# A change to a kernel

A Trainium2 kernel in raw Bass. Each change is traced through the code before it is run; then its result is given, and at the end why.

## The inputs

From the reference program:

~~~python
D_MODEL = 2048
BATCH = 1
SEQ = 256
DEPTH = 2
N_MIXERS = 2
N_LAYERS_A = (DEPTH + 1) // 2
N_LAYERS_B = DEPTH // 2
DSA_PATTERNS = ((128, 1), (512, 4), (2048, 16))
DSA_GROUPS = len(DSA_PATTERNS)
DSA_HEADS = 16
DSA_HEAD_DIM = 128
DSA_WIDTH = DSA_HEADS * DSA_HEAD_DIM
DSA_BLOCK = 128
DSA_IN = 3 * DSA_GROUPS * DSA_WIDTH + DSA_WIDTH
MLA_HEADS = 16
MLA_Q_RANK = 512
MLA_KV_RANK = 512
MLA_NOPE = 128
MLA_ROPE = 64
MLA_V = 128
MLA_WIDTH = MLA_HEADS * MLA_V
MLA_IN = MLA_Q_RANK + MLA_KV_RANK + MLA_ROPE + MLA_WIDTH
MLA_QBLOCK = 128
ROPE_THETA = 10000.0
RMS_EPS = 1e-6
LN_EPS = 1e-5
DEEPNORM_ALPHA = (2 * DEPTH) ** 0.25
DEEPNORM_BETA = (8 * DEPTH) ** -0.25
D_MIX = D_MODEL
GLA_W = D_MIX // 4
GDN_W = D_MIX // 4
DIFF_W = D_MIX // 2
GLA_HEADS = 4
GLA_DV = GLA_W // GLA_HEADS
GLA_DK = GLA_DV // 2
GLA_RANK = 16
GLA_TAU = 16.0
GDN_HEADS = 4
GDN_D = GDN_W // GDN_HEADS
CONV_K = 4
DIFF_HEADS = 4
DIFF_DV = DIFF_W // DIFF_HEADS
DIFF_D = DIFF_DV // 2
CHUNK = 64
def setup_inputs(seed=0):
    out = dict(first_inputs(seed))
    for name, value in second_inputs(seed + 1).items():
        if name != "x":
            out[name + "_2"] = value
    return out
def setup_inputs(seed=0):
    import zlib
    import numpy as np
    out = dict(_drawn_inputs(seed))
    spreads = {}
    factors = {'mla_q_norm': 8.0,
     'mla_kv_norm': 8.0,
     'ln_g': 3.44,
     'norm_w_2': 3.26,
     'b_ada_2': 3.564,
     'gla_b_lr_2': 8.0,
     'gla_norm_w_2': 8.0,
     'gdn_norm_w_2': 6.493,
     'diff_q_norm_w_2': 8.0,
     'diff_k_norm_w_2': 8.0,
     'diff_norm_w_2': 7.683}
    for name, (base, spread) in spreads.items():
        noise = np.random.default_rng([zlib.crc32(name.encode()), seed]).standard_normal(out[name].shape)
        drawn = base * np.exp(spread * noise) if base else spread * noise
        out[name] = __import__('jax').numpy.asarray(drawn.astype(out[name].dtype))
    for name, factor in factors.items():
        out[name] = (out[name] * factor).astype(out[name].dtype)
    return out
~~~

## The kernel

This version passes the check below. Parts that the changes do not touch are left out, as marked.

~~~python
from contextlib import ExitStack
import concourse.bass as bass
import numpy as np
from concourse import mybir
F32 = mybir.dt.float32
F32R = mybir.dt.float32r
I32 = mybir.dt.int32
ALU = mybir.AluOpType
ACT = mybir.ActivationFunctionType
AX_X = mybir.AxisListType.X
P = 128
D = 2048
KT = D // P
T = 2
BW = 512
# ... lines 16 to 90 left out
AT_GDN = (38, 62)
AT_UW, AT_STEPS, AT_LEVELS = 15, 16, 4
AT_GLA = 78
AT_DIFF = (94, 114)
AT_TICKS = (99, 120)
AT_SPREAD = 105
# ... lines 97 to 147 left out
    def sync(self):
        self.eng.wait_ge(self.sem, self.n)
# ... lines 150 to 153 left out
def program(nc, io, out):
    with ExitStack() as ctx:
        def sb(name, cols, dt=F32):
            return ctx.enter_context(nc.sbuf_tensor(name, [P, cols], dt))
        def sem(name):
            return ctx.enter_context(nc.semaphore(name))
# ... lines 160 to 177 left out
        small = sb("small", 512)
# ... lines 179 to 182 left out
        AR = sb("arena", ARENA)
# ... lines 184 to 196 left out
        TP = [ctx.enter_context(nc.psum_tensor(f"turn{a}", [P, BW], F32)) for a in range(2)]
        SP = ctx.enter_context(nc.psum_tensor("scores", [P, BW], F32))
        PV = ctx.enter_context(nc.psum_tensor("attended", [P, BW], F32))
# ... lines 200 to 226 left out
        dve_self, act_self, pool_self, pe_self = sem("dve_self"), sem("act_self"), sem("pool_self"), sem("pe_self")
# ... lines 228 to 235 left out
        affined, gate_spread, gate_copied = sem("affined"), sem("gate_spread"), sem("gate_copied")
# ... lines 237 to 240 left out
        def S(name):
            if name not in named:
                named[name] = sem(name)
            return named[name]
# ... lines 245 to 302 left out
        LAY = HEADS_END + D
# ... lines 304 to 315 left out
        WT = quad(HEADS_END - 512)
        ST = [take(256, a).rearrange("p (h n) -> p h n", h=2) for a in (1536, 1792)]
        VNEW = [take(256, 2048).rearrange("p (h n) -> p h n", h=2), GB[:, 0:2, :]]
        OS2 = WT
# ... lines 320 to 343 left out
        OG = take(1024, LAY + 1024).rearrange("p (a n) -> p a n", a=8)
# ... lines 345 to 350 left out
        GT = take(D, CT0)
# ... lines 352 to 442 left out
        def _(pe):
# ... lines 444 to 582 left out
            def attend(n, par, vals):
# ... lines 584 to 586 left out
                mm(PV[:, 0:w], PTS[:, par, 0:128], vals(0), start=True, stop=True)
                mm(PV[:, w:2 * w], PTS[:, par, 128:256], vals(0), start=True, stop=False)
                mm(PV[:, w:2 * w], PTS[:, par, 256:384], vals(1), start=False, stop=True).then_inc(attended, 1)
# ... lines 590 to 596 left out
            def attend_pair(m, h, vals):
# ... lines 598 to 600 left out
                mm(PV[:, 0:256], PTS[:, h, 0:128], vals(0), start=True, stop=True)
                mm(PV[:, 256:512], PTS[:, h, 128:256], vals(0), start=True, stop=False)
                mm(PV[:, 256:512], PTS[:, h, 256:384], vals(1), start=False, stop=True).then_inc(S("diff_attended"), 1)
# ... lines 604 to 614 left out
            def windows():
# ... lines 616 to 621 left out
                for i in range(DSA_ITERS):
                    for g in range(GROUPS):
                        a, B = 3 * i + g, group_base(i, g)
                        for src, what, at, done in ((QN, 0, Q_TURN, q_turned), (KN, 2, K_TURN, k_turned)):
                            yield B + at
# ... lines 627 to 638 left out
                            summed(B + at, 4 * a)
                        for k in range(6):
                            yield B + TICKS + 2 * k
# ... lines 642 to 652 left out
                            if k >= 4:
                                summed(B + TICKS + 2 * k, 4 * a + 4)
# ... lines 655 to 806 left out
            def gates(l):
# ... lines 808 to 834 left out
                for q in range(2):
                    for t in range(T):
                        ins = mm(PV[:, 4 * q + 2 * t:4 * q + 2 * t + 2], LA[:, t, q * P:(q + 1) * P], CST[:, K_CHI:K_CHI + 2],
                                 start=True, stop=True)
                ins.then_inc(S("gla_sums"), 1)
            def mixers(l):
                def natural(hp, j):
                    tiles(TP[0], lambda o, a: nc.tensor.transpose(
                        o, CT[:, 4 * j + 2 * hp + a // 2, (a % 2) * P:(a % 2 + 1) * P], IDENT), done="gdn_turned")
# ... lines 844 to 853 left out
                for hp in range(2):
                    u, B = 2 * l + hp, AT_GDN[hp]
                    yield B
                    pe.wait_ge(S("gdn_natural"), 3 * u + 3)
                    pe.wait_ge(S("gdn_scaled"), u + 1)
                    if hp == 1:
                        pe.wait_ge(S("gdn_out_copied"), u)
                    for src, bank in ((QS, TP[0]), (KS, TP[1]), (QE, SP)):
                        tiles(bank, lambda o, a: nc.tensor.transpose(o, src[:, a, :], IDENT))
                    tiles(PV, lambda o, a: mm(o, GB[:, a, :], TRI, start=True, stop=True), done="gdn_scaled_turned")
                    yield B + 1
# ... lines 865 to 867 left out
                    yield B + 3
                    pe.wait_ge(S("gdn_c"), u * 6 + 1)
                    tiles(TP[0], lambda o, a: nc.tensor.transpose(o, CL[:, a, :], IDENT), done="gdn_g")
                    for k in range(1, 6):
                        yield B + AT_LEVELS + 2 * (k - 1)
# ... lines 873 to 875 left out
                        yield B + AT_LEVELS + 2 * (k - 1) + 1
# ... lines 877 to 879 left out
                    yield B + AT_UW
# ... lines 881 to 884 left out
                    for n in range(4):
                        t, cc = n // 2, n % 2
                        old, new = ST[n % 2], ST[(n + 1) % 2]
                        if n == 0:
                            yield B + AT_STEPS
                            pe.wait_ge(S("gdn_u"), u + 1)
                            pe.wait_ge(S("gdn_w"), u + 1)
                        else:
                            yield B + AT_STEPS + 2 * n - 1
# ... lines 894 to 897 left out
                            for h in range(2):
                                a = 2 * h + t
                                mm(PV[:, a * P:(a + 1) * P], QEZ[cc][:, a, :], old[:, h, :], start=False, stop=False,
                                   skip_group_check=True)
                            if hp == 0:
# ... lines 903 to 905 left out
                            yield B + AT_STEPS + 2 * n
# ... lines 907 to 912 left out
                        for h in range(2):
                            a = 2 * h + t
                            ins = mm(PV[:, a * P:(a + 1) * P], QK[:, a, :], vals[h], start=n == 0 and h == 0, stop=n == 3,
                                     skip_group_check=True)
                        if hp == 1 and n < 2:
                            yield AT_GLA + 1 + 2 * n
# ... lines 919 to 924 left out
                    ins.then_inc(S("gdn_out"), 1)
                yield AT_GLA + 9
# ... lines 927 to 933 left out
                yield AT_GLA + 10
                pe.wait_ge(S("gla_keys"), l + 1)
                pe.wait_ge(S("gdn_out_copied"), 2 * l + 2)
                for n in range(3):
                    t, cc = n // 2, n % 2
                    if n == 2:
                        yield AT_GLA + 12
                        pe.wait_ge(S("gla_state"), 3 * l + 1)
                    for q in range(2):
                        ins = mm((SP, PV, SP)[n][:, q * 256:(q + 1) * 256], KTZ[:, cc, t, q * P:(q + 1) * P],
                                 GV[:, t, q * 256:(q + 1) * 256], start=True, stop=True)
                    ins.then_inc(S("gla_dstate"), 1)
                yield AT_GLA + 14
# ... lines 947 to 958 left out
                ins.then_inc(S("gla_out"), 1)
                for p in range(2):
                    d = 2 * (2 * l + p)
                    for q, x in enumerate((AQ, AK)):
                        yield (AT_DIFF[p], AT_TICKS[p] - 1)[q]
                        if q == 0:
                            if p == 0:
                                pe.wait_ge(S("gla_out_copied"), l + 1)
                            else:
                                pe.wait_ge(gate_copied, 4 * l + 4)
# ... lines 969 to 990 left out
                    if p == 0:
                        for q in range(4):
                            yield AT_SPREAD + q
                            if q > 1:
                                pe.wait_ge(gate_copied, 4 * l + q - 1)
# ... lines 996 to 998 left out
                            ins.then_inc(gate_spread, 1)
# ... lines 1000 to 1071 left out
        def _(act):
# ... lines 1073 to 1076 left out
            def round_half(c, q, n=BW):
# ... lines 1078 to 1088 left out
                A(hi[:, 2 * q:2 * q + 2, 0:n], RAW[:, c % 4, 2 * q:2 * q + 2, 0:n], ACT.Copy).then_inc(hi_made, 1)
            def round_narrow(c, n):
                act.wait_ge(raw_loaded[c % 4], 16 * (c // 4) + 16)
                act.wait_ge(half_used, 4 + 2 * (c - lag(c)) + 2)
                A(WH[:, c % 2].rearrange("p k n -> p (k n)")[:, 0:KT * n], RAW[:, c % 4].rearrange("p k n -> p (k n)")[:, 0:KT * n],
                  ACT.Copy).then_inc(hi_made, 2)
            roots = iter(range(100))
            def root(a):
                act.wait_ge(rt_arg, next(roots) + 1)
                A(a, a, ACT.Sqrt).then_inc(rt_made, 1)
            def hi_part(i, base, src):
                t, g = PARTS[i]
                A(XTH[:, 4 * g:4 * g + 4, t * P:(t + 1) * P], src.rearrange("p (k s) -> p k s", k=4), ACT.Copy).then_inc(turn_hi, 1)
            def hi_in(g):
                for t in range(T):
                    act.wait_ge(turned, 2 * g + t + 1)
                    A(XTH[:, 4 * g:4 * g + 4, t * P:(t + 1) * P], TP[t][:, :].rearrange("p (k s) -> p k s", k=4),
                      ACT.Copy).then_inc(turn_hi, 1)
# ... lines 1107 to 1117 left out
            def copy_pt(n, par):
                act.wait_ge(p_turned, 2 + n + 1)
                act.wait_ge(attended, n + 1)
                A(PTS[:, par, :], TP[0][:, 0:384], ACT.Copy).then_inc(pt_copied, 1)
            def block_done(c):
                act.wait_ge(half_used, 4 + 2 * c + 2)
            def evac(dst, par, t, **kw):
                return A(dst, PJ[par][t][:, 0:dst.shape[-1]], kw.pop("func", ACT.Copy), **kw)
            def windows():
                for i in range(DSA_ITERS):
                    for g in range(GROUPS):
                        a, B = 3 * i + g, group_base(i, g)
                        for dst, at, src, done in ((QT, Q_TURN, q_turned, qt_copied), (KTT, K_TURN, k_turned, kt_copied)):
                            yield B + at
                            act.wait_ge(src, 1 + a + 1)
                            own(A(dst[:, 0:2, :], TP[0][:, :].rearrange("p (h s) -> p h s", h=2), ACT.Copy))
                            A(dst[:, 2:4, :], TP[1][:, :].rearrange("p (h s) -> p h s", h=2), ACT.Copy).then_inc(done, 1)
                        for k in range(5):
                            yield B + TICKS + 2 * k
# ... lines 1137 to 1141 left out
            def y_turns():
                last = group_base(DSA_ITERS - 1, 2)
                for g in range(4):
                    for t in range(T):
                        yield last + Y_TURNS[2 * g + t]
                        act.wait_ge(turned, 8 + 2 * g + t + 1)
                        A(XTH[:, 4 * g:4 * g + 4, t * P:(t + 1) * P],
                          TP[t if g == 3 else 1][:, :].rearrange("p (k s) -> p k s", k=4), ACT.Copy).then_inc(turn_hi, 1)
# ... lines 1150 to 1166 left out
            for h in range(DSA_HALVES + 32):
# ... lines 1168 to 1177 left out
                if h == 11:
                    act.wait_ge(rows_turned, 1)
                    A(ADC, TP[0][:, 0:P], ACT.Copy).then_inc(S("ada_rows"), 1)
# ... lines 1181 to 1196 left out
            root(small[:, 16:17])
# ... lines 1198 to 1207 left out
            root(small[:, 17:18])
            for i in range(4, 8):
                hi_x(i)
            def rank_squares(q):
# ... lines 1212 to 1217 left out
                root(small[:, 16:32])
            def heads():
                for g, slot in enumerate(AT_RANKS):
# ... lines 1221 to 1223 left out
                    for t in range(T):
                        act.wait_ge(turned, 24 + 2 * g + t + 1)
                        A(CTH[:, 4 * g:4 * g + 4, t * P:(t + 1) * P], TP[t][:, :].rearrange("p (k s) -> p k s", k=4),
                          ACT.Copy).then_inc(turn_hi, 1)
                    if g == 0:
                        yield AT_KP[1]
                        act.wait_ge(kp_turned, 1)
                        A(KPT[:, :], TP[0][:, 0:256], ACT.Copy).then_inc(kp_copied, 1)
                for i in range(4):
                    for r in range(2):
# ... lines 1234 to 1236 left out
                        own(A(MQT[:, 2 * r:2 * r + 2, :], TP[0][:, :].rearrange("p (h s) -> p h s", h=2), ACT.Copy))
                        A(MKT[:, 2 * r:2 * r + 2, :], TP[1][:, :].rearrange("p (h s) -> p h s", h=2), ACT.Copy)\
# ... lines 1239 to 1246 left out
            def mla_turns():
                for g in range(4):
                    for t in range(T):
                        yield (76, 77, 78, 79, 81, 82, 98, 98)[2 * g + t]
                        act.wait_ge(turned, 28 + 2 * g + t + 1)
                        A(XTH[:, 4 * g:4 * g + 4, t * P:(t + 1) * P],
                          TP[t if g == 3 else 1][:, :].rearrange("p (k s) -> p k s", k=4), ACT.Copy).then_inc(turn_hi, 1)
            def mla_evac(slot):
# ... lines 1255 to 1269 left out
                if slot == NARROW + 1:
                    own(A(KPX[0:64, :], PJ[b % 2][0][0:64, 0:256], ACT.Copy))
                for t in range(T):
# ... lines 1273 to 1280 left out
                    else:
                        src = PJ[b % 2][t][:, :].rearrange("p (h n) -> p h n", h=2)
                        own(A(MKN[:, r, t, :].rearrange("p (h n) -> p h n", h=2), src[:, :, 0:128], ACT.Copy))
                        own(A(MVN[:, r, t, :].rearrange("p (h n) -> p h n", h=2), src[:, :, 128:256], ACT.Copy))
# ... lines 1285 to 1310 left out
            def diag(t):
                act.wait_ge(S("rms_made"), t + 1)
                A(DIAG[:, t, :], IDENT, ACT.Copy, scale=small[:, 34 + t:35 + t]).then_inc(S("diag_made"), 1)
# ... lines 1314 to 1328 left out
            def hi_exact(i):
                t, g = PARTS[i]
                ks, tok = slice(4 * g, 4 * g + 4), slice(t * P, (t + 1) * P)
                A(XTH[:, ks, tok], XE[:, ks, tok], ACT.Copy).then_inc(turn_hi, 1)
# ... lines 1333 to 1335 left out
            root(small[:, 16:17])
            for q in range(4):
                square_x(0, q)
            root(small[:, 18:19])
            diag(0)
            affine(0, 0)
            root(small[:, 17:18])
# ... lines 1343 to 1346 left out
            root(small[:, 19:20])
# ... lines 1348 to 1355 left out
            def gates(l):
                yield AT_DQ
                act.wait_ge(S("dq_turned"), l + 1)
                for a in range(2):
                    own(A(DT[:, 2 * a:2 * a + 2, 3:259], TP[a][:, :].rearrange("p (j s) -> p j s", j=2), ACT.Copy))
                own.sync()
                act.sem_inc(S("conv_src"), 1)
                yield AT_GATES
                act.wait_ge(S("gdn_abs"), l + 1)
                own(A(GS[:, 16:24], GS[:, 16:24], ACT.Exp))
                own(A(GS[:, 24:32], GS[:, 24:32], ACT.Exp))
                own(A(EA, ALG, ACT.Exp))
                own.sync()
                A(GS[:, 16:24], GS[:, 16:24], ACT.Ln, bias=1.0).then_inc(S("gdn_exps"), 1)
                yield AT_GATES + 2
                act.wait_ge(S("gdn_sums"), l + 1)
                A(E32, SP[:, 0:32], ACT.Exp).then_inc(S("gdn_sum_exps"), 1)
                yield AT_GATES + 3
                act.wait_ge(S("gla_abs"), l + 1)
                own(A(GA[1], GA[1], ACT.Exp))
                own.sync()
                A(GA[1], GA[1], ACT.Ln, bias=1.0).then_inc(S("gla_ln"), 1)
                yield AT_DECAY + 5
                act.wait_ge(S("gla_sums"), l + 1)
                tn = "p (t n) -> p t n"
                own(A(EB, TP[0][:, :].rearrange(tn, t=T), ACT.Exp))
                own(A(EN, TP[0][:, :].rearrange(tn, t=T), ACT.Exp, scale=-1.0))
                own(A(ET, TP[1][:, :].rearrange(tn, t=T), ACT.Exp))
                A(GS[:, 96:104], PV[:, 0:8], ACT.Exp).then_inc(S("gla_exps"), 1)
                yield AT_DECAY + 6
                act.wait_ge(S("lam_sums"), l + 1)
                A(EL, EL, ACT.Exp).then_inc(S("lam_exp"), 1)
            def mixers(l):
                def natural(u, j):
# ... lines 1390 to 1395 stand in the diff
                    A(CT[:, 4 * j:4 * j + 4, :], CT[:, 4 * j:4 * j + 4, :], ACT.Silu).then_inc(S("gdn_silu"), 1)
                    yield AT_NATURAL[j]
                    if j == 2:
                        act.wait_ge(S("convolved"), 3 * l + 3)
                    natural(2 * l, j)
                    if j == 1:
                        yield AT_NATURAL[j] + 2
                        root(small[:, 16:32])
                for hp in range(2):
                    u, B = 2 * l + hp, AT_GDN[hp]
                    yield B
                    act.wait_ge(S("gdn_scaled_turned"), u + 1)
                    own(A(QST, TP[0][:, :].rearrange("p (a n) -> p a n", a=4), ACT.Copy))
                    own(A(KST, TP[1][:, :].rearrange("p (a n) -> p a n", a=4), ACT.Copy))
                    own.sync()
                    act.sem_inc(S("gdn_turned_copied"), 1)
                    act.wait_ge(S("gdn_spans"), u + 1)
                    own(A(LOW, LOW, ACT.Exp, scale=-1.0))
                    A(QK, QK, ACT.Exp).then_inc(S("gdn_spans_exp"), 1)
                    for k in range(1, 6):
                        yield B + AT_LEVELS + 2 * (k - 1)
                        if hp == 1 and k == 1:
                            root(small[:, 16:32])
                        act.wait_ge(S("gdn_g"), u * 6 + k + 1)
                        A(GTT, TP[0][:, :].rearrange("p (a n) -> p a n", a=4), ACT.Copy).then_inc(S("gdn_g_copied"), 1)
                    yield B + AT_UW
                    act.wait_ge(S("gdn_uw"), u + 1)
                    A(WT, TP[1][:, :].rearrange("p (a n) -> p a n", a=4), ACT.Copy).then_inc(S("gdn_w"), 1)
                    if hp == 0:
                        for j in range(3):
                            yield B + AT_STEPS + 2 * j + 1
# ... lines 1427 to 1446 stand in the diff
                        dst = (DQT, DKT)[q][p]
                        own(A(dst[:, 0:2, :], TP[0][:, :].rearrange("p (h s) -> p h s", h=2), ACT.Copy))
                        A(dst[:, 2:4, :], TP[1][:, :].rearrange("p (h s) -> p h s", h=2), ACT.Copy)\
                            .then_inc(S("diff_copied"), 1)
                    n0 = 64 + l * 8 + p * 4
                    m0 = 2 * (2 * l + p)
                    for k in range(7):
                        yield AT_TICKS[p] + k
                        if k in (3, 5):
                            h = k // 5
                            act.wait_ge(S("diff_prob_turned"), m0 + h + 1)
                            if m0 + h > 1:
                                act.wait_ge(S("diff_attended"), m0 + h - 1)
                            A(PTS[:, h, :], TP[0][:, 0:384], ACT.Copy).then_inc(S("diff_prob_copied"), 1)
                        if k < 4:
                            exps(n0 + k, k % 2, lambda t: NM[:, 0, k, t:t + 1], lambda t: LS[:, 0, k, t:t + 1], pair=m0 + k // 2)
                        if k in (4, 6):
                            h = k // 6
                            act.wait_ge(S("diff_attended"), m0 + h + 1)
                            if 2 * l + p > 0:
                                act.wait_ge(S("y_ready"), 2 * l + p)
# ... lines 1468 to 1475 stand in the diff
                        root(small[:, 16:32])
                    for t in range(T):
                        act.wait_ge(turned, 44 + 16 * l + 2 * g + t + 1)
                        A(XTH[:, 4 * g:4 * g + 4, t * P:(t + 1) * P], TP[t][:, :].rearrange("p (k s) -> p k s", k=4),
                          ACT.Copy).then_inc(turn_hi, 1)
            for l in range(LAYERS):
                c0 = C_LAYERS + l * LAYER_CHUNKS
                p0 = B_LAYERS % 2
                def evac_in(b):
                    block_done(c0 + (4 * b if b else 3))
                    par = (p0 + b) % 2
                    if b == 1:
                        own(A(LRT[0:32, :], PJ[par][0][0:32, 0:256], ACT.Copy))
                    if b == 8:
                        act.wait_ge(S("gdn_turned"), 6 * l + 6)
                    if b == 11:
                        act.wait_ge(S("gla_scaled"), l + 1)
                        act.wait_ge(S("gla_keys"), l + 1)
                    if b == 12:
                        act.wait_ge(S("gla_keys"), l + 1)
                    if b == 13:
                        act.wait_ge(S("gla_out"), l + 1)
                    if b == 14:
                        act.wait_ge(S("gla_out_read"), l + 1)
                    for t in range(T):
                        if b == 1:
                            continue
                        if b == 0:
                            own(evac(DQN[:, t, :], par, t))
                        elif b <= 3:
                            own(A(DT[:, 4 * (b - 1) + 2 * t:4 * (b - 1) + 2 * t + 2, 3:259],
                                  PJ[par][t][:, :].rearrange("p (j s) -> p j s", j=2), ACT.Copy))
                        elif b in (6, 7, 11, 15):
# ... lines 1509 to 1546 left out
                if l + 1 < LAYERS:
# ... lines 1548 to 1552 left out
                    root(small[:, 18:19])
# ... lines 1554 to 1562 left out
                    root(small[:, 19:20])
# ... lines 1564 to 1571 left out
        def _(dve):
# ... lines 1573 to 1690 left out
            def windows():
                for i in range(DSA_ITERS):
                    for g in range(GROUPS):
                        a, B = 3 * i + g, group_base(i, g)
                        for k in range(6):
                            yield B + TICKS + 2 * k
# ... lines 1697 to 1701 left out
                            if k >= 2:
                                h = k - 2
                                dve.wait_ge(attended, 2 + 4 * a + h + 1)
                                pv = PV[:, 0:256].rearrange("p (t n) -> p t n", t=T)
# ... lines 1706 to 1717 left out
                    yield B + 9
# ... lines 1719 to 1875 left out
            def heads():
# ... lines 1877 to 1910 left out
                for i in range(4):
# ... lines 1912 to 1931 left out
                    for k in range(6):
# ... lines 1933 to 1936 left out
                        if k >= 2:
# ... lines 1938 to 1943 left out
                            for t in range(T):
                                y = Y[:, t, i * BW + h * P:i * BW + h * P + P]
                                own(V.scalar_tensor_tensor(out=y, in0=PV[:, t * P:(t + 1) * P], scalar=RL[:, h, t:t + 1],
# ... lines 1947 to 2040 left out
            def quad_ps(bank):
                return bank[:, :].rearrange("p (a n) -> p a n", a=4)
# ... lines 2043 to 2094 left out
            def mixers(l):
# ... lines 2096 to 2121 left out
                def flat(x, hp):
                    return x[:, 2 * hp:2 * hp + 2, :].rearrange("p h t -> p (h t)")
                def norm_qk(hp):
                    root_take(SUM, RT)
                    own(V.scalar_tensor_tensor(out=QS, in0=QS, scalar=HD ** -0.5, in1=bcast(RT[:, 0:4], P, 2),
                                               op0=ALU.mult, op1=ALU.mult))
                    own(V.tensor_tensor(KS, KS, bcast(RT[:, 4:8], P, 2), ALU.mult))
                def scale_qk(hp):
                    own.sync()
                    own(V.tensor_tensor(QE, QS, bcast(flat(EG, hp), P, 2), ALU.mult))
                    own(V.tensor_copy(GB, bcast(flat(G8, hp), P, 2)))
                    own.sync()
                    dve.sem_inc(S("gdn_scaled"), 1)
                for j in range(2):
                    for k in range(4):
                        yield AT_CONV + 8 * j + k
                        conv(j, k)
                        if j == 1 and k == 2:
                            lambdas()
                yield AT_NATURAL[1] + 1
                dve.wait_ge(S("gdn_natural"), 6 * l + 2)
                squares(QS, SUM[:, 0:4], D4)
                squares(KS, SUM[:, 4:8], D4)
                own.sync()
                root_arg(1.0, RMS_EPS, SUM)
                yield AT_CONV + 16
                conv(2, 0)
                yield AT_CONV + 17
                conv(2, 1)
                norm_qk(0)
                yield AT_CONV + 18
                conv(2, 2)
                yield AT_CONV + 19
                conv(2, 3)
# ... lines 2156 to 2161 stand in the diff
                def out_norm_end(hp):
                    dve.wait_ge(S("gates_made"), 4 * l + 1)
                    for t in range(T):
                        y = Y[:, t, 512 + hp * 256:512 + (hp + 1) * 256].rearrange("p (h n) -> p h n", h=2)
                        own(V.tensor_tensor(y, y, OS2.rearrange("p (h t) n -> p h t n", t=2)[:, :, t, :], ALU.mult))
                    own.sync()
                def values(u, n):
                    dve.wait_ge(S("gdn_ws"), u * 3 + n)
                    cc, t = n % 2, n // 2
                    for h in range(2):
                        own(V.scalar_tensor_tensor(out=VNEW[n % 2][:, h, :], in0=TP[1][:, h * P:(h + 1) * P],
                                                   scalar=CST[:, K_CHI + 2 + cc:K_CHI + 3 + cc],
                                                   in1=UZ[cc][:, 2 * h + t, :], op0=ALU.mult, op1=ALU.add))
                    own.sync()
                    dve.sem_inc(S("gdn_values"), 1)
                def state(u, n):
                    dve.wait_ge(S("gdn_dstate"), u * 3 + n + 1)
                    cc, t, hp = n % 2, n // 2, u % 2
                    for h in range(2):
                        o, ds = ST[(n + 1) % 2][:, h, :], SP[:, h * P:(h + 1) * P]
                        if n == 0:
                            own(V.tensor_copy(o, ds))
                        else:
                            own(V.scalar_tensor_tensor(out=o, in0=ST[n % 2][:, h, :], scalar=CD[:, cc, 2 * hp + h, t:t + 1],
                                                       in1=ds, op0=ALU.mult, op1=ALU.add))
                    own.sync()
                    dve.sem_inc(S("gdn_state"), 1)
                def diff_squares(p, x, q, t):
                    if t == 0:
                        dve.wait_ge(S("diff_in"), 6 * l + 3 * p + q + 1)
                    squares(x[p][:, t, :].rearrange("p (h n) -> p h n", h=4), DSUM[:, 8 * q + 4 * t:8 * q + 4 * t + 4], D4)
                def diff_scaled(p, x, q, part):
                    v8 = x[p].rearrange("p t (h n) -> p (t h) n", h=4)
# ... lines 2195 to 2205 left out
                for hp in range(2):
                    u, B = 2 * l + hp, AT_GDN[hp]
                    yield B
                    dve.wait_ge(S("gdn_scaled_turned"), u + 1)
                    for a in range(4):
                        gc = GC[:, 2 * hp + a // 2, a % 2:a % 2 + 1]
                        row = PV[:, a * P:(a + 1) * P]
# ... lines 2213 to 2218 left out
                    yield B + 1
                    for n in range(2):
                        own(V.tensor_tensor(QEZ[n], quad_ps(SP), bcast(COL[:, n, :], 4, 1), ALU.mult))
                    own(V.tensor_tensor(KTL, KS, bcast(flat(ET8, hp), P, 2), ALU.mult))
                    own(V.tensor_tensor(KBG, KS, bcast(flat(BEG, hp), P, 2), ALU.mult))
                    yield B + 2
                    dve.wait_ge(S("gdn_spans_exp"), u + 1)
                    dve.wait_ge(S("gdn_products"), u + 1)
                    for a in range(4):
                        own(V.scalar_tensor_tensor(out=LOW[:, a, :], in0=TP[0][:, a * P:(a + 1) * P],
                                                   scalar=BET[:, 2 * hp + a // 2, a % 2:a % 2 + 1], in1=LOW[:, a, :],
                                                   op0=ALU.mult, op1=ALU.mult))
                    own(V.tensor_tensor(QK, quad_ps(TP[1]), QK, ALU.mult))
# ... lines 2232 to 2238 left out
                    yield B + 3
                    dve.wait_ge(S("gdn_g"), u * 6 + 1)
                    own(V.scalar_tensor_tensor(out=TIT, in0=quad_ps(TP[0]), scalar=-1.0, in1=bcast(IDENT, 4, 1),
# ... lines 2242 to 2245 left out
                    if hp == 1:
                        out_norm_root(0)
                    for k in range(1, 6):
                        yield B + AT_LEVELS + 2 * (k - 1)
                        if k == 1:
                            dve.wait_ge(S("gdn_natural"), 3 * u + 3)
                            own(V.tensor_tensor(VB, VB, bcast(flat(BET, hp), P, 2), ALU.mult))
# ... lines 2253 to 2257 left out
                        yield B + AT_LEVELS + 2 * (k - 1) + 1
                        dve.wait_ge(S("gdn_z"), u * 5 + k)
                        own(V.tensor_tensor(TI, TI, quad_ps(TP[1]), ALU.subtract))
                        own(V.tensor_tensor(TIT, TIT, quad_ps(SP), ALU.subtract))
                        own.sync()
                        dve.sem_inc(S("gdn_t"), 1)
                        if hp == 1:
                            if k == 1:
                                root_take(SUM, RT)
                            elif k == 2:
                                scaled(OS2, OS2, RT[:, 0:4], DNW)
# ... lines 2269 to 2271 left out
                                diff_squares(0, AQ, 0, k - 4)
                    yield B + AT_UW
                    dve.wait_ge(S("gdn_uw"), u + 1)
                    for n in range(2):
                        own(V.tensor_scalar(UZ[n], quad_ps(TP[0]), CST[:, K_CHI + n:K_CHI + n + 1], None, ALU.mult))
                    own.sync()
                    dve.sem_inc(S("gdn_u"), 1)
                    yield B + AT_STEPS
                    state(u, 0)
                    if hp == 1:
                        dve.wait_ge(S("gla_in"), 2 * l + 2)
                        q, k = GQK[:, :, 0:256], GQK[:, :, 256:512]
                        own(V.scalar_tensor_tensor(out=GQE.rearrange(tn, t=T), in0=EB, scalar=64 ** -0.5, in1=q,
                                                   op0=ALU.mult, op1=ALU.mult))
                        own(V.tensor_tensor(GKE.rearrange(tn, t=T), k, EN, ALU.mult))
                        own.sync()
                        dve.sem_inc(S("gla_scaled"), 1)
                    for n in range(1, 4):
                        yield B + AT_STEPS + 2 * n - 1
                        values(u, n)
                        yield B + AT_STEPS + 2 * n
                        if n < 3:
                            state(u, n)
                            if hp == 0:
                                dve.wait_ge(S("gdn_natural"), 6 * l + 3 + n)
                                squares((QS, KS)[n - 1], SUM[:, 4 * n - 4:4 * n], D4)
                                if n == 2:
                                    own.sync()
                                    root_arg(1.0, RMS_EPS, SUM)
                            else:
                                diff_squares(0, AK, 1, n - 1)
                                if n == 2:
                                    own.sync()
# ... lines 2305 to 2314 stand in the diff
                    else:
                        root_take(DSUM, DRT)
                        out_norm_root(1)
                yield AT_GLA + 7
                dve.wait_ge(S("gla_turned_copied"), 2 * l + 2)
                for n in range(2):
                    own(V.tensor_tensor(GQZ[n], GQT, bcast(COL[:, n, :], 4, 1), ALU.mult))
                    own(V.tensor_scalar(GKZ[n], GKT, CST[:, K_CHI + n:K_CHI + n + 1], None, ALU.mult))
                own.sync()
                dve.sem_inc(S("gla_masked"), 1)
                yield AT_GLA + 8
                root_take(SUM, RT)
                scaled(OS2, OS2, RT[:, 0:4], DNW)
                yield AT_GLA + 9
                out_norm_end(1)
                for n in range(2):
                    own(V.scalar_tensor_tensor(out=KTZ[:, n], in0=GQK[:, :, 256:512], scalar=CST[:, K_CHI + n:K_CHI + n + 1],
                                               in1=ET, op0=ALU.mult, op1=ALU.mult))
                own.sync()
                dve.sem_inc(S("gla_keys"), 1)
                own(V.memset(SBD, 0.0))
                own.sync()
                yield AT_GLA + 10
                for n in range(3):
                    if n > 0:
                        yield AT_GLA + 10 + n
                    dve.wait_ge(S("gla_dstate"), 3 * l + n + 1)
                    for q2 in range(2):
                        for hf in range(2):
                            rows, cols = slice(64 * hf, 64 * hf + 64), slice(P * hf, P * hf + P)
                            o = SBD[rows, n, q2, cols]
                            ds = (SP, PV, SP)[n][rows, q2 * 256 + P * hf:q2 * 256 + P * hf + P]
                            if n == 0:
                                own(V.tensor_copy(o, ds))
                            else:
                                own(V.scalar_tensor_tensor(out=o, in0=SBD[rows, n - 1, q2, cols],
                                                           scalar=DEC[rows, q2, n:n + 1], in1=ds, op0=ALU.mult, op1=ALU.add))
                    own.sync()
                    dve.sem_inc(S("gla_state"), 1)
                    if n > 0:
                        diff_scaled(0, AQ, 0, n - 1)
                    else:
                        dve.wait_ge(S("gla_att"), l + 1)
                        for q2 in range(2):
                            own(V.tensor_tensor(ATT[:, 4 * q2:4 * q2 + 4, :], quad_ps(TP[q2]), bcast(TRI, 4, 1), ALU.mult))
                        own.sync()
                        dve.sem_inc(S("gla_att_masked"), 1)
                yield AT_GLA + 13
# ... lines 2363 to 2374 stand in the diff
                yield AT_GLA + 16
                diff_scaled(0, AK, 1, 0)
                yield AT_GLA + 17
                diff_scaled(0, AK, 1, 1)
                for t in range(T):
                    yield AT_GLA + 18 + t
                    diff_scaled(0, AK, 1, 2 + t)
                def gla_end(part):
                    if part == 0:
                        root_take(SUM, RT)
                        scaled(OG, OG, RT[:, 0:8], GNW)
                    else:
                        dve.wait_ge(S("gates_made"), 4 * l + 2)
                        for t in range(T):
                            y = Y[:, t, 0:512].rearrange("p (h n) -> p h n", h=4)
                            own(V.tensor_tensor(y, y, OG[:, 4 * t:4 * t + 4, :], ALU.mult))
                        own.sync()
                        dve.sem_inc(S("gla_out_read"), 1)
                def join(m, h):
                    e, o = 2 * h, 2 * h + 1
                    dve.wait_ge(exped, 2 + 64 + 2 * m + 2)
                    own(V.reciprocal(RL[:, e:o + 1, :], LS[:, 0, e:o + 1, :]))
                    own.sync()
                    own(V.tensor_scalar(RL[:, o, :], RL[:, o, :], NLAM, None, ALU.mult))
                    own.sync()
                    if m > 1:
                        dve.wait_ge(S("diff_prob_turned"), m - 1)
                    for t, cols in enumerate((slice(0, 128), slice(128, 384))):
                        own(V.tensor_scalar(PD[:, h, cols], PR[:, 1, cols], RL[:, o, t:t + 1], None, ALU.mult))
                    for t, cols in enumerate((slice(0, 128), slice(128, 384))):
                        dve.wait_ge(dve_self, own.n - 1)
                        own(V.scalar_tensor_tensor(out=PD[:, h, cols], in0=PR[:, 0, cols], scalar=RL[:, e, t:t + 1],
                                                   in1=PD[:, h, cols], op0=ALU.mult, op1=ALU.add))
                    own.sync()
                    dve.sem_inc(S("diff_joined"), 1)
                u4 = UD.rearrange("p t h n -> p (t h) n")
                for p in range(2):
                    n0 = 64 + l * 8 + p * 4
                    for k in range(5):
                        yield AT_TICKS[p] + k
                        if k in (2, 4):
                            join(2 * (2 * l + p) + k // 4, k // 4)
                        if k < 4:
                            maxima(n0 + k, k % 2, HD ** -0.5, 3, NM[:, 0, k, :], h=k)
                        if p == 0 and k < 2:
                            gla_end(k)
                    def out_squares():
                        dve.wait_ge(S("diff_att_copied"), 2 * (2 * l + p) + 2)
                        squares(u4, SUM[:, 0:4], SQD.rearrange("p (a n) -> p a n", a=4))
                        own.sync()
                        root_arg(256.0, RMS_EPS, SUM)
                    def out_end():
                        dve.wait_ge(S("gates_made"), 4 * l + 3 + p)
                        y = Y[:, :, 1024 + p * 512:1536 + p * 512]
                        own(V.tensor_tensor(y, y, UD.rearrange("p t h n -> p t (h n)"), ALU.mult))
                        own.sync()
                        dve.sem_inc(S("y_ready"), 1)
# ... lines 2432 to 2441 stand in the diff
                            elif q == 1:
                                diff_squares(1, AQ, 0, 1)
                                own.sync()
                                root_arg(128.0, RMS_EPS, DSUM)
                            elif q == 2:
                                root_take(SUM, RT)
                                scaled(u4, u4, RT[:, 0:4], DFN, OML)
                            else:
                                out_end()
                        yield AT_SPREAD + 4
                        root_take(DSUM, DRT)
                        for part in range(4):
                            yield AT_SPREAD + 4 + part
                            diff_scaled(1, AQ, 0, part)
                        for t in range(T):
                            yield AT_DIFF[1] - 2 + t
                            diff_squares(1, AK, 1, t)
                        own.sync()
                        root_arg(128.0, RMS_EPS, DSUM)
                        yield AT_DIFF[1] + 1
                        root_take(DSUM, DRT)
                        for part in range(4):
                            yield AT_DIFF[1] + 1 + part
                            diff_scaled(1, AK, 1, part)
                for g in range(4):
                    yield AT_TURNS[g]
                    if g == 2:
                        root_take(SUM, RT)
                        scaled(u4, u4, RT[:, 0:4], DFN, OML)
                        out_end()
                    for t in range(T):
                        dve.wait_ge(turn_hi, 44 + 16 * l + 2 * g + t + 1)
                        hi = XTH[:, 4 * g:4 * g + 4, t * P:(t + 1) * P].bitcast(F32)
                        V.tensor_tensor(XTL[:, 4 * g:4 * g + 4, t * P:(t + 1) * P],
                                        TP[t][:, :].rearrange("p (k s) -> p k s", k=4), hi, ALU.subtract).then_inc(turn_lo, 1)
                    if g == 0:
                        out_squares()
            for l in range(LAYERS):
# ... lines 2480 to 2485 stand in the diff
                    own.sync()
                    if t == 1:
                        dve.sem_inc(dve_evacuated, 1)
                    own(V.tensor_tensor(X[:, t, cols], X[:, t, cols], o, ALU.add))
                def gated_last(t):
                    if t == 0:
                        dve.wait_ge(S("first_tokens"), 2 + l + 1)
                    else:
                        block_done(out0 + OUT_LAST[3])
                    gated(t, 3)
                    own.sync()
                    dve.sem_inc(S("x_block"), 1)
                early, side = Side(gates(l)), Side(mixers(l))
                dve.sem_inc(dve_evacuated, 2)
                for h in range(AHEAD, HALVES):
                    slot = h - 3
                    early.upto(slot)
                    side.upto(slot)
                    if h == NARROW:
                        low_narrow(chunk_at(c0, h), IN_COLS[1][1])
                    elif h != NARROW + 1:
                        low_in(c0, h)
                    if h < IN_HALVES and h % 8 == 0:
                        dve.sem_inc(dve_evacuated, 1)
                    if slot == CLEAR_AT and l + 1 < LAYERS:
                        own.sync()
                        dve.sem_inc(S("cleared"), 1)
                    if slot >= IN_HALVES and slot % 2 and (slot - IN_HALVES) // 2 in OUT_LAST:
                        b = OUT_LAST.index((slot - IN_HALVES) // 2)
                        block_done(out0 + OUT_LAST[b])
                        own.sync()
                        for t in range(T):
                            gated(t, b)
# ... lines 2519 to 2617 left out
~~~

## The check

Each version is built for the chip and then run in the instruction-level simulator with its race detector on. The run must end, and the outputs must be finite and agree with the reference within bounds. A version can fail by a data race, a semaphore race, a deadlock, NaN or inf, wrong values, a read of memory that it has not written, or a refusal by the build. The simulator fills memory that was never written with NaN and refuses most reads of bytes that still belong to an earlier tile.

## Change 1, to the kernel above

~~~diff
--- before.py
+++ after.py
@@ -1390,6 +1390,9 @@
                     act.wait_ge(S("gdn_turned"), 3 * u + j + 1)
                     A((QS, KS, VB)[j], TP[0][:, :].rearrange("p (a n) -> p a n", a=4), ACT.Copy)\
                         .then_inc(S("gdn_natural"), 1)
+                def gdn_out(u):
+                    act.wait_ge(S("gdn_out"), u + 1)
+                    A(OS2, PV[:, :].rearrange("p (a n) -> p a n", a=4), ACT.Copy).then_inc(S("gdn_out_copied"), 1)
                 for j in range(3):
                     yield AT_CONV + 8 * j + 4
                     act.wait_ge(S("convolved"), 3 * l + j + 1)
@@ -1427,20 +1430,32 @@
                             natural(2 * l + 1, j)
                         yield B + AT_STEPS + 5
                         root(small[:, 16:32])
+                        yield B + AT_STEPS + 6
+                        gdn_out(u)
                 for q in range(2):
                     yield AT_GLA + 1 + 2 * q
                     act.wait_ge(S("gla_turned"), 2 * l + q + 1)
                     A((GQT, GKT)[q], TP[0][:, :].rearrange("p (a n) -> p a n", a=4), ACT.Copy).then_inc(S("gla_turned_copied"), 1)
                 yield AT_GLA + 6
                 root(DSUM)
+                gdn_out(2 * l + 1)
                 yield AT_GLA + 8
                 root(small[:, 16:32])
+                yield AT_GLA + 14
+                act.wait_ge(S("gla_out"), l + 1)
+                for t in range(T):
+                    own(A(OG[:, 4 * t:4 * t + 4, :], TP[t][:, :].rearrange("p (a n) -> p a n", a=4), ACT.Copy))
+                own.sync()
+                act.sem_inc(S("gla_out_copied"), 1)
                 yield AT_GLA + 16
                 root(small[:, 16:32])
                 for p in range(2):
                     for q in range(2):
                         if p == 1:
                             yield (AT_SPREAD + 3, AT_DIFF[1])[q]
+                            if q == 0:
+                                act.wait_ge(gate_spread, 4 * l + 4)
+                                A(GT[:, 3 * BW:4 * BW], TP[1][:, :], ACT.Copy).then_inc(gate_copied, 1)
                             root(DSUM)
                         yield (AT_DIFF[p], AT_TICKS[p] - 1)[q]
                         act.wait_ge(S("diff_turned"), 2 * (2 * l + p) + q + 1)
@@ -1468,8 +1483,12 @@
                             A(UD[:, :, h, :], PV[:, :].rearrange("p (t n) -> p t n", t=T), ACT.Copy)\
                                 .then_inc(S("diff_att_copied"), 1)
                     if p == 0:
-                        yield AT_SPREAD + 1
-                        root(small[:, 16:32])
+                        for q in range(3):
+                            yield AT_SPREAD + q
+                            act.wait_ge(gate_spread, 4 * l + q + 1)
+                            A(GT[:, q * BW:(q + 1) * BW], TP[q % 2][:, :], ACT.Copy).then_inc(gate_copied, 1)
+                            if q == 1:
+                                root(small[:, 16:32])
                 for g in range(4):
                     yield AT_TURNS[g]
                     if g == 2:
@@ -2156,6 +2175,7 @@
                 yield AT_CONV + 20
                 scale_qk(0)
                 def out_norm_root(hp):
+                    dve.wait_ge(S("gdn_out_copied"), 2 * l + hp + 1)
                     squares(OS2, SUM[:, 0:4], D4)
                     own.sync()
                     root_arg(128.0, RMS_EPS, SUM)
@@ -2305,10 +2325,6 @@
                                     root_arg(128.0, RMS_EPS, DSUM)
                         elif hp == 0:
                             norm_qk(1)
-                    dve.wait_ge(S("gdn_out"), u + 1)
-                    own(V.tensor_copy(OS2, quad_ps(PV)))
-                    own.sync()
-                    dve.sem_inc(S("gdn_out_copied"), 1)
                     if hp == 0:
                         yield B + AT_STEPS + 7
                         scale_qk(1)
@@ -2363,12 +2379,8 @@
                 diff_scaled(0, AQ, 0, 2)
                 yield AT_GLA + 14
                 diff_scaled(0, AQ, 0, 3)
-                dve.wait_ge(S("gla_out"), l + 1)
-                for t in range(T):
-                    own(V.tensor_copy(OG[:, 4 * t:4 * t + 4, :], quad_ps(TP[t])))
-                own.sync()
-                dve.sem_inc(S("gla_out_copied"), 1)
                 yield AT_GLA + 15
+                dve.wait_ge(S("gla_out_copied"), l + 1)
                 squares(OG, SUM[:, 0:8], SQG)
                 own.sync()
                 root_arg(128.0, RMS_EPS, SUM)
@@ -2432,10 +2444,6 @@
                     if p == 0:
                         for q in range(4):
                             yield AT_SPREAD + q
-                            dve.wait_ge(gate_spread, 4 * l + q + 1)
-                            own(V.tensor_copy(GT[:, q * BW:(q + 1) * BW], TP[q % 2][:, :]))
-                            own.sync()
-                            dve.sem_inc(gate_copied, 1)
                             if q == 0:
                                 diff_squares(1, AQ, 0, 0)
                                 out_squares()
@@ -2480,6 +2488,7 @@
                 c0, b0 = C_LAYERS + l * LAYER_CHUNKS, B_LAYERS + l * LAYER_BLOCKS
                 out0 = chunk_at(c0, IN_HALVES)
                 def gated(t, b):
+                    dve.wait_ge(gate_copied, 4 * l + b + 1)
                     cols = slice(b * BW, (b + 1) * BW)
                     o = AR[:, 0:BW] if t else SQD[:, 0:BW]
                     own(V.tensor_tensor(o, PJ[(b0 + b) % 2][t][:, :], GT[:, cols], ALU.mult))
~~~

### Trace

1. Diff, hunk by hunk.
 - ACT `mixers` gains `gdn_out(u)`: wait `gdn_out`, copy PV to OS2, increment `gdn_out_copied`.
 - ACT calls it at `B + AT_STEPS + 6` for hp=0 and after `root(DSUM)` at `AT_GLA + 6` for hp=1. ACT copies TP[0], TP[1] to OG at `AT_GLA + 14`. It copies TP[1] to the last GT quarter at `AT_SPREAD + 3`.
 - ACT copies GT quarters 0 to 2 at `AT_SPREAD + q`, with the SUM root at q=1.
 - DVE `out_norm_root` gains a wait on `gdn_out_copied`.
 - DVE loses the OS2 copy, its wait on `gdn_out`, a sync and an increment.
 - DVE loses the OG copy, its wait on `gla_out`, a sync and an increment, and gains a wait on `gla_out_copied`.
 - DVE loses the four GT copies with their `gate_spread` waits, syncs and increments.
 - `gated` gains a wait on `gate_copied`.

2. Legality. Each new ACT instruction reads one fp32 PSUM bank and writes SBUF. ScalarE may read PSUM at fp32 alignment. The views match those of existing copies: `A(WT, TP[1]...)` has OS2's shape, since `OS2 = WT`. OG has eight blocks, and t=0 takes 0:4, t=1 takes 4:8. GT is 2048 columns, so four slices of 512 cover it. Nothing is refused on this ground.

3. Yield order on ACT. For hp=0, B=38: the root is at 59, `gdn_out` at 60, and the next B is 62. Later come 79, 81, 84, 86, 92, 94, then `AT_DIFF[0]`=94. The p=0 ticks run 99 to 105, then 105, 106, 107, 108 and 114. All are non-decreasing.

4. Does the OS2 copy of hp=0 deadlock? For l=0, u=0, ACT waits for `gdn_out` >= 1. PE raises it after n=3, whose last part is at slot 60. That part needs `values(u, 3)`, which DVE does at slot 59. Then DVE's `norm_qk(1)` needs the root that ACT issues at 59, before its new wait. PE for hp=1 waits `gdn_out_copied` >= u, which is 1, and ACT supplies 1. For l=1, hp=1 it waits for 3, and the third copy is ACT's u=2. No cycle appears.

5. Does the hp=1 copy deadlock through the roots? ACT at 84 runs `root(DSUM)`, whose argument DVE makes at n=2, slot 82. Only then does ACT wait `gdn_out` >= 2l+2. DVE at 84 performs `root_take(DSUM, DRT)`, already served, and then waits `gdn_out_copied` >= 2l+2. PE's `gdn_out` needs DVE values of slot 83. The chain advances. The next root is at slot 86, after DVE's `out_norm_root(1)`, so the order of arguments and roots is unchanged.

6. Does the ACT write to OS2 hit a reader of WT or of the previous OS2? PE's reads of WT precede the matmul carrying `gdn_out`; MATMULs complete in program order, so the wait covers them. DVE's uses of the hp=0 OS2 end inside the hp=1 level loop. The call of `out_norm_end(0)` is in lines left out, but ACT itself rewrites WT at `B + AT_UW` for hp=1 after `gdn_uw`, and that hand-over was already there. The new write comes after it in ACT's queue. On the read side, DVE at slot 65 calls `out_norm_root(0)`, which waits 2l+1, and every later OS2 access follows that wait on DVE.

7. PV. After `gdn_out`, PE next writes PV at slot 62 (hp=1), behind `gdn_out_copied`, or at `AT_GLA + 10`, behind `wait_ge(gdn_out_copied, 2l+2)`. DVE reads PV for hp=1 only after `gdn_scaled_turned`, itself behind the same wait. The bank has one user at a time, as the Trainium skill's PSUM page demands for engines sharing a bank and quadrant.

8. OG. PE's `gla_out` comes at slot 92 and ACT waits l+1. Two own copies, a sync, then the increment: both writes have landed. DVE's `squares(OG...)` follows its wait for l+1. PE's next use of TP at `AT_DIFF[0]` waits `gla_out_copied`. Could ACT overwrite bytes DVE still reads under another name? The arena map is left out. DVE's work up to `gla_keys`, `gla_att_masked` and the states feeds PE before `gla_out`. What follows on DVE is `diff_scaled` on AQ. The same helper runs on AK at `AT_GLA + 16` onward while OG is live, so its scratch is no OG alias.

9. Does the removed sync after `diff_scaled(0, AQ, 0, 3)` expose AQ to PE? The helper's tail is left out. The final AK call, `diff_scaled(1, AK, 1, part)`, has no sync or increment after it in the printed code, yet PE must read AK; the hand-over therefore sits inside the helper.

10. GT, PE against ACT. PE at q=2 waits `gate_copied` 4l+1 and at q=3 waits 4l+2. ACT copies q=0 from TP[0], q=1 from TP[1], q=2 from TP[0], q=3 from TP[1], each behind `gate_spread` 4l+q+1. For l=0 the values are 1, 2, 3, 4; for l=1, 5 to 8. The count of four per layer is kept, and PE's `wait_ge(gate_copied, 4l+4)` at 114 is met by the slot 108 copy. The q=3 copy precedes `root(DSUM)`, and neither depends on the other.

11. Roots during the spread. DVE issues the SUM argument at q=0 and the DSUM argument at q=1. ACT takes SUM at 106 and DSUM at 108. DVE's `root_take(SUM, RT)` at 107 needs the 106 root only. DVE's `out_squares` needs `diff_att_copied`, from ACT at k=6, slot 105, ahead of its GT copies. No cycle.

12. GT bytes alias the CT area. Does ACT now write where DVE still works? At slot 105, ahead of its GT copies, ACT waits `diff_attended` m0+2, which descends from `diff_joined` for h=1, raised after DVE's `own.sync()` at slot 103. All earlier DVE accesses are thus finished. Later DVE work, `diff_squares`, `out_squares` and `scaled`, interleaved with live GT quarters before as well, so its scratch cannot lie there.

13. Removed syncs in the spread. At q=2 `scaled(u4, ...)` writes UD and at q=3 `out_end()` reads it; a `own.sync()` used to stand between. VectorE needs a wait for read-after-write, per the Trainium skill's VectorE page. The g == 2 branch has `scaled(u4...)` directly followed by `out_end()`, and slots 86 and 87 have `scaled(OS2...)` then `out_norm_end(1)`, whose only wait in front is `gates_made`. So the hand-over must lie in `scaled`, whose body is left out. At q=0 to q=1, `out_squares` has its own sync before D4 is reused.

14. GT's reader. `gated(t, b)` waits `gate_copied` >= 4l+b+1; for b=0, l=0 that is 1, and ACT queue order is FIFO, so quarter b has landed. b=3 waits 4l+4. The last copy is at slot 108, while `gated` starts beyond `IN_HALVES`, so it cannot stall. The next layer's overwrite goes through later hand-overs from DVE.

15. Weighing. Each moved copy carries its producer wait, and each DVE consumer has a new wait with a matching count. The riskiest new access is ACT's write of GT over the aliased CT area, closed by ACT's earlier `act.wait_ge(S("diff_attended"), m0 + h + 1)`. Next is UD without the removed sync, whose deciding body is unseen but is used back to back in passing code. The forecast is a pass, with leftover doubt about the hidden arena map and helpers.

Verdict before the run: it passes the check (chance of passing: 86 in 100).

### Result

The version failed with a data race.

~~~text
RaceCondition: Single-core race (core 0)
WRITE(arena) without proper synchronization with prior op READ(arena) which is PE instruction #7690, but this WRITE is only synchronized with PE instructions through #7677.
Prior Instruction I-10245 :  PE Matmult wait:S[gdn_values]>=3 out=[dt.float32@attended_set+128:[[512, 128], [1, 128]]] in=[dt.float32@arena_set+13348:[[14764, 128], [1, 128]], dt.float32@arena_set+2944:[[14764, 128], [1, 128]]] start_tensor_calc=False stop_tensor_calc=True tile_size=(128, 128) tile_position=(0, 0) 
Current Instruction I-24073 : DVE TensorCopy out=[dt.float32@arena_set+13348:[[14764, 128], [1, 512]]] in=[dt.float32@arena_set+2436:[[14764, 128], [1, 4], [0, 128]]]  update:S[dve_self]++1
~~~

## Trying a fix

The unsynchronized WRITE is the DVE TensorCopy to arena column 13348, 512 wide, from a 4-value broadcast: `V.tensor_copy(GB, bcast(flat(G8, hp), P, 2))` in `scale_qk`. The READ is PE #7690, 128 columns at 13348, waiting `gdn_values` >= 3 and writing PV column 128, so u=0, n=3, h=0. Its operand is `VNEW[1]`, which is `GB[:, 0:2, :]`. DVE is ordered only through PE #7677. The change deleted DVE's `gdn_out` wait along with the OS2 copy; that wait also guarded `scale_qk(1)` at `B + AT_STEPS + 7`. Waiting for `gdn_out` >= u+1 there covers both heads' matmuls; `gdn_out_copied` would also add ACT's copy, which GB does not need. For hp=1, `out_norm_root(1)` already waits for ACT's copy. The other deleted waits show no such printed reuse.

~~~diff
--- before.py
+++ after.py
@@ -2328,4 +2328,5 @@
                     if hp == 0:
                         yield B + AT_STEPS + 7
+                        dve.wait_ge(S("gdn_out"), u + 1)
                         scale_qk(1)
                     else:
~~~

DVE now passes the last n=3 matmul before overwriting GB, for u=0 and u=2. The count is the removed one, u+1, and PE reaches it after `values(u, 3)`, which DVE issues two slots earlier, so no cycle arises. No increments or space change. What remains is a race this one hid: ACT's writes to OG or GT over arena bytes whose map is left out, or a removed sync needed by a hidden helper. Those weigh modestly. Chance of passing: 84 in 100.

The patched version passed the check.

The run confirms that the restored `gdn_out` wait removes the race on GB and that no further fault shows in the check; the patched version was not run on a chip. The patch cures the fault. It holds `scale_qk(1)` back until PE's last step of hp=0, and every copy moved to ACT stays there. That `vals[h]` of n=3 is `VNEW[1]` rests partly on left-out lines, which bind `vals`.

## Why change 1 failed

An engine may overwrite bytes that another engine reads only after a wait that covers that read. Before the change, DVE's wait for PV's result, placed ahead of the OS2 copy, also did this for GB. `own.sync()` orders only DVE, and the slot numbers order issue within a queue, not engines against each other.

The increment of `gdn_out` rides on the step's last matmul, so the restored wait is a cure. The rule comes from the message and from the Trainium skill's architecture overview, which calls unsynchronised access to the same memory a real hazard. A chip is exposed too: GB could be overwritten while PE reads it, giving wrong values (not run).

The trace in hindsight. Step 1 recorded that DVE "loses the OS2 copy, its wait on `gdn_out`", but no later step asked what else that wait protected. Steps 6 and 7 followed OS2 and PV only. On DVE the removed wait's replacement is the `gdn_out_copied` wait in `out_norm_root`, which step 6 checked for OS2 alone. For hp=0 that wait comes at slot 65, whereas `scale_qk(1)` writes GB at slot 61.

The evidence was printed: the definition of `VNEW`, the `tensor_copy(GB, ...)` in `scale_qk`, and `yield B + AT_STEPS + 7` directly after the removed block. Step 4 even came up to this point on DVE, with `values(u, 3)` and `norm_qk(1)`, but did not go on to `scale_qk(1)`.

Step 15's "Each moved copy carries its producer wait, and each DVE consumer has a new wait" counted readers and missed a writer. It also ranked GT and UD as the risky places; the message names neither, and the patched version leaves both as the change made them.

To carry over. When a copy moves to another engine and takes its wait along, list every later write and read on the old engine up to the replacement wait, and resolve aliases such as `VNEW` onto `GB`: the old wait may have been what kept those writes behind another engine's accesses, or those reads behind its writes.
